# A change to a kernel

A Trainium2 kernel in raw Bass. Each change is traced through the code before it is run; then its result is given, and at the end why.

## The inputs

From the reference program:

~~~python
D_MODEL = 1024
BATCH = 1
SEQ = 512
DEPTH = 1
DEC_BATCH = 8
DEC_SEQ = 4
PAST_LEN = 4096
PAGE_SIZE = 128
HEAD_DIM = 64
Q_BLOCK = 128
NSA_HEADS = 8
NSA_KV_GROUPS = 2
NSA_HPG = NSA_HEADS // NSA_KV_GROUPS
CMP_LEN = 32
CMP_STRIDE = 16
CMP_HIDDEN = 2 * HEAD_DIM
SLC_LEN = 64
SLC_TOPN = 16
SLC_Q_BLOCK = 64
NSA_WIN = 512
FORCE_BONUS = 1.0e4
RWKV_HEADS = 8
RWKV_W = RWKV_HEADS * HEAD_DIM
R_DECAY = 64
R_ICLR = 64
R_GATE = 128
SHIFT_W = 3 * RWKV_W + R_DECAY + R_ICLR + R_GATE
GN_EPS = 64e-5
DIL_CONFIGS = ((128, 1), (512, 4), (2048, 16))
DIL_HPG = 4
DIL_HEADS = DIL_HPG * len(DIL_CONFIGS)
DIL_W = DIL_HEADS * HEAD_DIM
FF_HIDDEN = -(-8 * D_MODEL // (3 * 256)) * 256
NSA_Q = NSA_HEADS * HEAD_DIM
NSA_KV = 2 * NSA_KV_GROUPS * HEAD_DIM
NSA_GATE = 3 * NSA_HEADS
IN_SPLITS = (NSA_Q, NSA_KV, NSA_KV, NSA_KV, NSA_GATE, SHIFT_W, DIL_W, DIL_W, DIL_W, 3 * D_MODEL)
IN_W = sum(IN_SPLITS)
DEEPNORM_ALPHA = (2 * DEPTH) ** 0.25
DEEPNORM_BETA = (8 * DEPTH) ** -0.25
~~~

The reference program's inputs, by name, type and shape:

~~~text
x_prompt: float32 [1, 512, 1024]
x_sample: float32 [8, 4, 1024]
cache_nsa_cmp: float32 [1, 320, 2, 2, 128, 64]
cache_nsa_slc: float32 [1, 320, 2, 2, 128, 64]
cache_nsa_win: float32 [1, 8, 2, 2, 512, 64]
state_rwkv: float32 [1, 8, 8, 64, 64]
state_rwkv_shift: float32 [1, 8, 1, 1792]
cache_dil0: float32 [1, 8, 2, 4, 128, 64]
cache_dil1: float32 [1, 8, 2, 4, 512, 64]
cache_dil2: float32 [1, 8, 2, 4, 2048, 64]
page_table: int32 [8, 32]
c_prompt: float32 [1, 1024]
c_sample: float32 [8, 1024]
w_ada: float32 [1, 1024, 6144]
b_ada: float32 [1, 6144]
w_in: float32 [1, 1024, 8472]
phi_w1: float32 [1, 2, 32, 64, 128]
phi_pe: float32 [1, 2, 32, 64]
phi_w2: float32 [1, 2, 128, 64]
rw_mu: float32 [1, 1792]
rw_w0: float32 [1, 512]
rw_w2: float32 [1, 64, 512]
rw_a0: float32 [1, 512]
rw_a2: float32 [1, 64, 512]
rw_g2: float32 [1, 128, 512]
rw_kk: float32 [1, 512]
rw_ka: float32 [1, 512]
rw_rk: float32 [1, 8, 64]
rw_gn_g: float32 [1, 512]
rw_gn_b: float32 [1, 512]
w_br_a: float32 [1, 512, 1024]
w_br_b: float32 [1, 512, 1024]
w_br_c: float32 [1, 256, 1024]
w_o: float32 [1, 1024, 1024]
ln1_g: float32 [1, 1024]
ln1_b: float32 [1, 1024]
ln2_g: float32 [1, 1024]
ln2_b: float32 [1, 1024]
w_ffn1: float32 [1, 1024, 5632]
w_ffn2: float32 [1, 2816, 1024]
~~~

## The kernel

This version passes the check below. Parts that the changes do not touch are left out, as marked.

~~~python
import math
from contextlib import ExitStack
import numpy as np
import concourse.bass as bass
from concourse import mybir
P = 128
D = 1024
KD = D // P
SEQ = 512
DB, DT = 8, 4
NS = DB * DT
NT = SEQ + NS
HN = NT // 2
HD = 64
# ... lines 15 to 67 left out
        self.eng, self.sem, self.n = eng, sem, 0
# ... lines 69 to 88 left out
        sem, sb, ps = (f(nc, ctx, "ada") for f in (sem_maker, sb_maker, ps_maker))
# ... lines 90 to 194 left out
def modulation_rows(dve, m, turned, t0):
    for j in range(4):
        r = dve.tensor_tensor(m["modT"][:, t0 + 4 * j:t0 + 4 * j + 4, :],
                              turned.rearrange("p (i j c) -> p j i c", i=4, j=4)[:, j, :, 0:1 + DB],
                              m["prm"][:, PROW["b_ada"] + t0 + 4 * j:PROW["b_ada"] + t0 + 4 * j + 4]
                              .unsqueeze(2).to_broadcast([P, 4, 1 + DB]), ALU.add)
    return r
def modulate(dve, chain, out, x, modT, shift, scale):
# ... lines 203 to 208 left out
    chain(dve.tensor_tensor(os, xs, modT[:, scale:scale + KD, 1:9].unsqueeze(3).to_broadcast([P, KD, DB, DT]), ALU.mult))
    chain(dve.tensor_tensor(os, os, modT[:, shift:shift + KD, 1:9].unsqueeze(3).to_broadcast([P, KD, DB, DT]), ALU.add))
# ... lines 211 to 237 left out
        sem, sb, ps = (f(nc, ctx, "inp") for f in (sem_maker, sb_maker, ps_maker))
# ... lines 239 to 297 left out
        elif n in self.gates:
# ... lines 299 to 314 left out
        ident, acc, o = self.m["ident"], self.acc, self.o
# ... lines 316 to 441 left out
        dst = a[f"o_{name}_s"][0].rearrange("b v h t d -> (b v h) (t d)")
# ... lines 443 to 449 left out
    for i, (dst, src) in enumerate(pieces):
# ... lines 451 to 469 left out
class Mixer:
    def __init__(self, nc, a, m, ctx, proj):
        sem, sb, ps = (f(nc, ctx, "rw") for f in (sem_maker, sb_maker, ps_maker))
# ... lines 473 to 490 left out
        self.S = sb("S", [P, 4, HD])
# ... lines 492 to 514 left out
    at = staticmethod(lambda h: (slice((h % 2) * 64, (h % 2) * 64 + 64), h // 2))
# ... lines 516 to 522 left out
    def cols(self, e):
        return slice(SEQ, NT) if e == 0 else slice((e - 1) * P, e * P)
# ... lines 525 to 568 left out
    def prepare_tensor(self, pe):
# ... lines 570 to 576 left out
        for e in range(5):
            w = self.width(e)
            flat = lambda x: x[:, :, 0:w] if e == 0 else x[:, :, :]
            for which in range(2):
# ... lines 581 to 583 left out
                r = slice(64 * which, 64 * which + 64)
# ... lines 585 to 657 left out
    def prepare_vector(self, dve):
# ... lines 659 to 667 left out
        for e in range(5):
            w = self.width(e)
            over = lambda x: x.unsqueeze(2).to_broadcast([P, 4, w])
# ... lines 671 to 684 left out
            for j, n in enumerate((12, 13, 4, 5, 6, 7, 0, 1, 2, 3, 8, 9, 10, 11)):
                if e and j in (0, 2, 6, 10):
                    if j:
                        yield self.e_at(e, 0.1 * j)
                    g = slice(n, n + (4 if j else 2))
# ... lines 690 to 702 left out
            for f in range(4) if e else (slice(0, 4),):
# ... lines 704 to 748 left out
    def chunk_tensor(self, pe):
        pos, at = self.pos, self.at
        half = (slice(0, CH), slice(CH, P))
        pL, pY = self.blocks(self.B[:, 0]), self.blocks(self.B[:, 1])
        for t in range(4):
            kkf, rr = self.kkf[:, t % 2], self.rr[:, t % 2]
            for n, (lhs, rhs) in enumerate(((self.bb, kkf), (kkf, self.bb), (self.kp, kkf), (self.bb, rr), (self.kp, rr))):
# ... lines 756 to 761 left out
                for h in range(8):
                    p, f = at(h)
                    for c in range(2):
                        tc = slice(c * CH, (c + 1) * CH)
# ... lines 766 to 806 left out
    def chunk_vector(self, dve):
# ... lines 808 to 810 left out
        mask = lambda n: masks[:, n:n + 1, :].to_broadcast([P, 8, CH])
        mask4 = lambda n: masks[:, n:n + 1, :].unsqueeze(1).to_broadcast([P, 2, 4, CH])
# ... lines 813 to 848 left out
    def state_tensor(self, pe):
        pos, at, C, S = self.pos, self.at, self.C, self.S
        hc = lambda h: slice(h * HD, (h + 1) * HD)
        pc = lambda h: slice(pos(h) * HD, (pos(h) + 1) * HD)
        for c in range(NCH):
# ... lines 854 to 857 left out
            cb = slice((c % 2) * 64, (c % 2) * 64 + 64)
# ... lines 859 to 901 left out
    def state_scalar(self, act):
        c = Chain(act, self.sach)
        nc, C = self.nc, self.C
        for n in range(NCH):
            cb = slice((n % 2) * 64, (n % 2) * 64 + 64)
# ... lines 907 to 919 left out
    def state_vector(self, dve):
        C, S = self.C, self.S
# ... lines 922 to 924 left out
        for c in range(NCH):
            t = c // 2
            cb = slice((c % 2) * 64, (c % 2) * 64 + 64)
# ... lines 928 to 934 left out
            dve.tensor_tensor(S[:, :, :], S[:, :, :], self.gam[:, t % 2, :, c % 2:c % 2 + 1].to_broadcast([P, 4, HD]), ALU.mult).then_inc(self.sk, 1)
# ... lines 936 to 1012 left out
class SampleRecurrence:
# ... lines 1014 to 1017 left out
        self.S = sb("sS", [P, self.HR, HD])
# ... lines 1019 to 1026 left out
        st, HR = self.a["state_rwkv"][0].rearrange("b h i j -> (b h) i j"), self.HR
# ... lines 1028 to 1035 left out
    def vector(self, dve, start, pace):
        B = [P, self.HH, HD]
        over_i = lambda x: x.unsqueeze(1).to_broadcast(B)
        over_j = lambda x: x.unsqueeze(2).to_broadcast(B)
        c = Chain(dve, self.ch)
        for t in range(DT):
            r, d, k, kk, b = (self.q[t][:, j, :] for j in range(5))
            for i in range(2):
                at = start + pace * (2 * t + i)
                half = slice(i * self.HH, (i + 1) * self.HH)
# ... lines 1046 to 1080 left out
        sem, sb = (f(nc, ctx, "rws") for f in (sem_maker, sb_maker))
# ... lines 1082 to 1103 left out
class Compression:
# ... lines 1105 to 1108 left out
        sem, sb, ps = (f(nc, ctx, "cmp") for f in (sem_maker, sb_maker, ps_maker))
# ... lines 1110 to 1197 left out
    def tensor(self, pe):
# ... lines 1199 to 1216 left out
        def hidden(w):
# ... lines 1218 to 1222 left out
            for q in range(16):
                lo, hi = self.w1l[:, c // 2, q, :], self.w1h[:, c // 2, q, :]
                x = slice(q // 8, q // 8 + nw)
# ... lines 1226 to 1275 left out
    def keep_at(self, w):
        s, c = self.work[w]
        for k in range(self.mark[w], self.read(w)):
            h, kq = (k - self.mark[w]) // 2, (k - self.mark[w]) % 2
            yield (k, (slice(None), w % 2, slice(kq * 4, kq * 4 + 4), slice(h * P, h * P + self.rows(h))),
# ... lines 1281 to 1309 left out
    def vector(self, dve):
# ... lines 1311 to 1315 left out
        ch(dve.tensor_tensor(pt[:, :], pt[:, :], self.lane[:, 0:1].to_broadcast([P, 2 * DB]), ALU.add))
# ... lines 1317 to 1331 left out
        def result(w):
# ... lines 1333 to 1337 left out
            if v == 0:
                gp = slice(g * HD, (g + 1) * HD)
# ... lines 1340 to 1374 left out
class Dilated:
# ... lines 1376 to 1378 left out
    def __init__(self, nc, a, m, ctx, cmp):
        sem, sb = (f(nc, ctx, "sdi") for f in (sem_maker, sb_maker))
# ... lines 1381 to 1391 left out
        self.st = sb("st", [P, 6, 3, DT])
        self.four = sb("four", [DT, NS + P])
        self.oo = cmp.dbias[:, :, :].rearrange("p g n -> p (g n)")[:, 0:DT * HD].rearrange("p (t d) -> p t d", t=DT)
        self.tmp = m["ocT"][:, :, :].rearrange("p k t -> p (k t)")[:, 0:1024]
        (self.fl, self.qtr, self.qk, self.qd, self.loaded, self.sx, self.ex, self.ch, self.fin, self.ft, self.used, self.jch, self.qsp, self.zeroed,
         self.low, self.turned, self.least, self.top, self.wx, self.parts, self.whole) = (
            sem(n) for n in ("fl", "qtr", "qk", "qd", "loaded", "sx", "ex", "ch", "fin", "ft", "used", "jch", "qsp", "zeroed",
# ... lines 1399 to 1483 left out
    def scalar(self, act):
        nc, s, st = self.nc, self.s, self.st
        for g in range(3):
# ... lines 1487 to 1490 left out
            i.then_inc(self.ex, 1)
# ... lines 1492 to 1494 left out
    def vector(self, dve):
        cmp, m = self.cmp, self.m
        q, qt, s, st, o, oo, new = self.q, self.qt, self.s, self.st, self.o, self.oo, self.new
# ... lines 1498 to 1500 left out
        dve.tensor_copy(self.pick.rearrange("p t (b s) -> p t b s", s=4),
                        m["ident"][0:NS, 0:NS].rearrange("p (b t) -> p t b", t=DT).unsqueeze(3).to_broadcast([NS, DT, DB, 4])).then_inc(self.qk, 1)
# ... lines 1503 to 1512 left out
        ident = m["ident"][:, :].rearrange("p (j n) -> p j n", n=4)
        c(dve.tensor_reduce(self.tmp[:, 0:NS], ident, AX, ALU.add))
        c(dve.tensor_copy(self.quad[:, :].rearrange("p (j n) -> p j n", n=4), self.tmp[:, 0:NS].unsqueeze(2).to_broadcast([P, NS, 4])))
        over_n = lambda x, n: x.unsqueeze(1).to_broadcast([P, n, DT, HD])
        over_t = lambda x, n: x.unsqueeze(2).to_broadcast([P, n, DT, HD])
        over_d = lambda x, n: x.unsqueeze(3).to_broadcast([P, n, DT, HD])
# ... lines 1519 to 1537 left out
        for i, (g, v, p) in enumerate(self.order):
# ... lines 1539 to 1543 left out
            for j, (y, k, n) in enumerate(pieces):
# ... lines 1545 to 1549 left out
                if v == 1 and p == 0 and j == 0:
                    dve.wait_ge(self.ex, g + 1)
# ... lines 1552 to 1575 left out
        c(dve.tensor_tensor(o[:, :, :, :], o[:, :, :, :], st[:, 4, :, :].unsqueeze(3).to_broadcast([P, 3, DT, HD]), ALU.mult))
# ... lines 1577 to 1580 left out
        for h in range(4):
            r = slice((h % 2) * HD, (h % 2) * HD + HD)
            dve.tensor_copy(m["ocT"][r, h // 2, SEQ:NT].rearrange("p (b t) -> p b t", t=DT),
                            cmp.pK[0:HD, 0, 0:P].rearrange("p (t h b) -> p h b t", t=DT, h=4)[:, h])
    def join(self, dve):
        st, u = self.st, self.JOIN
# ... lines 1587 to 1590 left out
        dve.tensor_copy(self.four[:, NS:].rearrange("p (j n) -> p j n", n=4), self.four[:, 0:NS].unsqueeze(2).to_broadcast([DT, NS, 4])).then_inc(self.least, 1)
        yield u + 2.5
        dve.wait_ge(self.turned, 2)
        dve.tensor_tensor(st[:, 3], self.side(u + 1)[:, 0:DT].unsqueeze(1).to_broadcast([P, 3, DT]), st[:, 0], ALU.subtract).then_inc(self.top, 1)
        yield u + 3.05
        dve.wait_ge(self.wx, 1)
        dve.wait_ge(self.ex, 3)
# ... lines 1598 to 1602 left out
        c(dve.tensor_tensor(st[:, 4], st[:, 3], st[:, 1, 2:3, :].to_broadcast([P, 3, DT]), ALU.mult))
# ... lines 1604 to 1631 left out
def trunk(nc, a, m):
    BR = (("w_br_b", "obT", 4, 1), ("w_br_a", "oaT", 4, 0), ("w_br_c", "ocT", 2, 2))
# ... lines 1634 to 1637 left out
    raw = [("A", 0), ("A", 1), ("O", 0), ("A", 2)] + [x for n in range(2, KD) for x in ((("A", n + 1),) if n + 1 < KD else ()) + (("O", n - 1),)] + [("O", KD - 1)]
# ... lines 1639 to 1642 left out
    with ExitStack() as ctx:
        sem, sb, ps = (f(nc, ctx, "trk") for f in (sem_maker, sb_maker, ps_maker))
# ... lines 1645 to 1655 left out
        hh, hl = sb("hh", [P, KD, NT], F32R), sb("hl", [P, KD, NT], F32R)
# ... lines 1657 to 1661 left out
        oa, ob, oc = (flat(m[n][:, :, :]) for n in ("oaT", "obT", "ocT"))
# ... lines 1663 to 1680 left out
        prm, modT, ident = m["prm"], m["modT"], m["ident"]
# ... lines 1682 to 1701 left out
        def slot(r):
            kind, i = raw[r]
            return i % 2 if kind == "A" else 2 if kind == "O" else i % 3
        def wait_raw(eng, r):
            if r == 0:
                eng.wait_ge(m["w0_in"], 16 * 3)
            else:
                eng.wait_ge(loaded[slot(r)], 16 * sum(3 if raw[j][0] == "A" else 1 for j in range(1, r + 1) if slot(j) == slot(r)))
        def raw_rows(r):
            return m["w0"][:, :] if r == 0 else w[:, slot(r), :]
        def taken(eng, r):
            kind, i = raw[r]
            if kind == "A":
                eng.wait_ge(wlow, i + 1)
            elif kind == "O":
# ... lines 1717 to 1723 left out
        def pair(x, i):
# ... lines 1725 to 1729 left out
        def piece(i):
            shape = dict(k=KD) if i < N1 else dict(k=2)
            return tuple(pair(x, i).rearrange("p (k n) -> p k n", **shape) for x in (True, False))
# ... lines 1733 to 1735 left out
        def chunk(p):
            k0, k1 = XP[p], (XP + (NB,))[p + 1]
            at = 0
            for _, src, nk, _ in BR:
                if k0 < at + nk:
                    return slice(k0, k1), m[src][:, k0 - at:k1 - at, :]
# ... lines 1742 to 1751 left out
        with nc.Block() as block:
            @block.sync
            def _(sp):
                def load(r):
                    kind, i = raw[r]
                    s = slot(r)
                    before = [j for j in range(1, r) if slot(j) == s]
                    if before:
                        taken(sp, before[-1])
                    if kind == "A":
                        branch_weights(sp, a, w[:, s, :], i, loaded[s])
                        return
                    if kind == "O":
# ... lines 1765 to 1788 left out
                for n in range(2, KD):
                    gate(n, 0)
                    if n + 1 < KD:
                        load(at_raw[("A", n + 1)])
# ... lines 1793 to 1844 left out
            def _(pe):
                def gate_rows(first, bank):
                    for k in range(KD):
                        o = pz[:, bank + k // 4, (k % 4) * P:(k % 4 + 1) * P]
                        i = pe.matmul(o, modT[:, first + k, 0:1].to_broadcast([P, P]), ident[:, :], start=True, stop=True)
# ... lines 1850 to 1856 left out
                for n in range(KD):
# ... lines 1858 to 1862 left out
                    for b, (_, src, nk, _) in enumerate(BR):
# ... lines 1864 to 1872 left out
                        for k in range(nk):
                            if n == 0 and at + k in XP:
                                pe.wait_ge(xlow, XP.index(at + k) + 1)
                            c = slice((at + k) * P, (at + k + 1) * P)
# ... lines 1877 to 1893 left out
                def projected(t, k, c):
                    tc = slice(t * P, (t + 1) * P)
# ... lines 1896 to 1925 left out
                def half(i, h):
                    hi, lo = piece(i)
                    c0, c1 = SPLIT_AT[h:h + 2]
                    c = slice(c0, c1)
# ... lines 1930 to 1951 left out
                def tokens(i, t):
                    c, p = (i - N1) // (NF // 2), (i - N1) % (NF // 2)
                    hi, lo = piece(i)
                    tc = slice(t * P, (t + 1) * P)
# ... lines 1956 to 1960 left out
                def samples(i):
                    c, p = (i - N1) // (NF // 2), (i - N1) % (NF // 2)
                    r = slot(at_raw[("F", i)])
# ... lines 1964 to 2008 left out
            def _(act):
                c = Chain(act, ach)
                def weights(n, c0=0):
                    r = at_raw[("A", n)]
# ... lines 2013 to 2119 left out
            def _(dve):
                c = Chain(dve, ch)
                def weights(n, c0=0):
                    r = at_raw[("A", n)]
                    dve.wait_ge(whigh, n + 1)
                    split_low(dve, wl[:, n % 2, c0:], raw_rows(r)[:, c0:], wh[:, n % 2, c0:]).then_inc(wlow, 1)
                def widen(dst, first):
                    dve.tensor_copy(dst.rearrange("p k (b t) -> p k b t", t=DT),
                                    modT[:, first:first + KD, 1:9].unsqueeze(3).to_broadcast([P, KD, DB, DT])).then_inc(widened, 1)
# ... lines 2129 to 2160 left out
                over = lambda n: prm[:, PROW[n]:PROW[n] + KD].unsqueeze(2).to_broadcast([P, KD, 1 + DB])
# ... lines 2162 to 2176 left out
                def split(i):
# ... lines 2178 to 2183 left out
                    c(split_high(dve, pair(True, i), raw_rows(r)[:, 0:D]))
                    split_low(dve, pair(False, i), raw_rows(r)[:, 0:D], pair(True, i)).then_inc(wsplit, 1)
# ... lines 2186 to 2189 left out
                def statistics(e):
                    x = yb[e % 3][0:tok(e)]
                    dve.wait_ge(xin, 16 * (e + 1))
                    for cc in range(2):
                        h = slice(cc * 512, (cc + 1) * 512)
# ... lines 2195 to 2213 left out
                def modulated_low(e):
                    if e == 0:
                        dve.wait_ge(tt, 1)
                        xs = turned_s.rearrange("p k (b t) -> p k b t", t=DT)
                        of_seq = lambda t: modT[:, t * KD:(t + 1) * KD, 1:9].unsqueeze(3).to_broadcast([P, KD, DB, DT])
# ... lines 2219 to 2224 left out
                    tc = slice(ROWS[e] * P, (ROWS[e] + 1) * P)
# ... lines 2226 to 2266 left out
                def residual(e, cc, o):
                    q = slice(0, tok(e))
# ... lines 2269 to 2274 left out
                def outcome(n, e):
                    q = slice(0, tok(e))
# ... lines 2277 to 2310 left out
def prompt_attention(nc, a, m):
    SA = slopes(GRP * HPG)
    SC = slopes(12)
    units = []
    for qt in range(4):
        for n in (0, 2):
            units += [(qt, "A", (n, HPG + n + 1)), (qt, "A", (n + 1, HPG + n))]
    units += [(qt, "C", (h, h + 1)) for qt in range(4) for h in (0, 2)]
    NU = len(units)
# ... lines 2320 to 2325 left out
    with ExitStack() as ctx:
        sem, sb, ps = (f(nc, ctx, "pat") for f in (sem_maker, sb_maker, ps_maker))
        sb("early", [P, 6 * 1024 + 128])
        early = m["R"][:, :, :, :].rearrange("p i h n -> p (i h n)")
        qA = early[:, 0:2048].rearrange("p (n t) -> p n t", n=HPG)
        kA = early[:, 2048:3072].rearrange("p (i t) -> p i t", i=2)
        vA = early[:, 3072:4096].rearrange("p (i k c) -> p i k c", i=2, k=4)
        dist = early[:, 4096:6144].rearrange("p (n t) -> p n t", n=4)
        distc = early[:, 6144:6272].rearrange("p (n k) -> p n k", n=4)
        qC = sb("qC", [P, 6, SEQ])
        kC = sb("kC", [P, 6, SEQ])
        vC = sb("vC", [P, 4, 768])
        s_own = sb("s", [P, NSLOT - 4, 2, SEQ])
        s_hT = m["hT"][:, :, :].rearrange("p k t -> p (k t)")[:, 0:4 * 2 * SEQ].rearrange("p (i h t) -> p i h t", i=4, h=2)
        pT = sb("pT", [P, NPT, 2, SEQ])
        st = sb("st", [P, 4, 3, 3, 2])
        tot = sb("tot", [P, 4, 2, 2])
        pS = ps("pS", [P, 2, 2, 512])
        pX = ps("pX", [P, 2, 512])
        pO = ps("pO", [P, 512])
        pM = ps("pM", [P, 512])
        wada = m["ringA"]
        mm = sb("mm", [P, 2, 512])
        loadedC, qs, sc, added, topped, ex, weighed, scaled, tr, ka, kd, pv, okept, ch = (
# ... lines 2350 to 2355 stand in the diff
            return s_hT[:, i] if i < 4 else s_own[:, i - 4]
        def item(w):
            qt, kind, heads = units[w // 3]
            return qt, kind, heads, w % 3
        def keys(w):
            qt, kind, _, b = item(w)
            if kind == "A" and b == 0:
                return 0, NC_P
            k0 = max(0, qt - 1) if kind == "C" and b == 0 else 0
            return k0, (qt + 1 - k0) * P
        def width(w):
            return -(-keys(w)[1] // P) * P
        def by_dve(w):
            return w % 3 == 1
        def copied(eng, w):
            n = len([x for x in range(w + 1) if by_dve(x)])
            if n:
                eng.wait_ge(kd, n)
            if w + 1 - n:
                eng.wait_ge(ka, w + 1 - n)
        def score_operands(w, hh):
            qt, kind, heads, b = item(w)
            h = heads[hh]
            k0, n = keys(w)
            r = slice(hh * HD, (hh + 1) * HD)
            qc = slice(qt * P, (qt + 1) * P)
            if kind == "C":
# ... lines 2383 to 2385 left out
        def bias_operands(w, hh):
            qt, kind, heads, b = item(w)
            h = heads[hh]
            k0, n = keys(w)
            if kind == "C":
                return dist[:, 1 + b, (3 - qt + k0) * P:SEQ], SC[4 * b + h]
            return distc[:, qt, 0:NC_P] if b == 0 else dist[:, 0, (3 - qt) * P:SEQ], SA[h]
        def value_rows(w, hh):
            qt, kind, heads, b = item(w)
            h = heads[hh]
            k0, n = keys(w)
            if kind == "C":
                c0 = (4 * b + h) * HD
                return [vC[:, k, c0:c0 + HD] for k in range(k0, qt + 1)]
            r = slice(hh * HD, (hh + 1) * HD)
            return [m["vc"][0:NC_P, DB, 0, r]] if b == 0 else [vA[:, b - 1, k, r] for k in range(qt + 1)]
        def place(w, hh):
            _, kind, heads, _ = item(w)
            h = heads[hh]
            c = (hh if kind == "A" else (w // 3) % 2) * P
            return pO[(h % 2) * HD:(h % 2) * HD + HD, c:c + P]
        with nc.Block() as block:
            @block.sync
            def _(sp):
                for l in range(2 * KD):
                    if l >= 4:
                        sp.wait_ge(mstep, l - 3)
                    t = (2 + 2 * (l // KD)) * KD * P
                    sp.dma_start(wada[:, l % 4, :], a["w_ada"][0, l % KD * P:(l % KD + 1) * P, t:t + ADA_W]).then_inc(wl[l % 4], 16)
                    if l == KD - 1:
                        for buf, name in ((qC, "qc"), (kC, "kc")):
                            t = TILE0[name] * P
                            sp.dma_start(buf[:, :, :], a["PT"][t:t + 768, 0:SEQ].rearrange("(n p) t -> p n t", p=P)).then_inc(loadedC, 16)
                        c = TM_COL["vc"]
                        sp.dma_start(vC[:, :, :], a["TM"][0:SEQ, c:c + 768].rearrange("(k p) c -> p k c", p=P)).then_inc(loadedC, 16)
                        sp.dma_start(dist[:, 1:4, :], a["c_dist"][1:4].rearrange("n p k -> p n k")).then_inc(loadedC, 16)
                sample_loads(sp, a, m)
            @block.gpsimd
            def _(pool):
# ... lines 2425 to 2436 stand in the diff
                        window_load(pool, a, m, w - win_at)
            @block.tensor
            def _(pe):
                def score(w):
                    if w >= 2:
                        pe.wait_ge(added, 2 * (w - 1))
                    n = keys(w)[1]
                    for hh in range(2):
                        q, k = score_operands(w, hh)
# ... lines 2446 to 2452 stand in the diff
                    for k in range(-(-n // P)):
                        c = min(P, n - k * P)
                        for hh in range(2):
                            i = pe.transpose(pX[0:c, hh, k * P:(k + 1) * P], slot(w)[:, hh, k * P:k * P + c], m["ident"][:, :])
                    i.then_inc(tr, 1)
                def values(w):
                    copied(pe, w)
                    if w % 6 == 0 and w:
                        pe.wait_ge(okept, w // 6)
                    vs = [value_rows(w, hh) for hh in range(2)]
                    for k in range(len(vs[0])):
                        for hh in range(2):
                            v = vs[hh][k]
# ... lines 2466 to 2471 stand in the diff
                        if l == KD:
                            pe.wait_ge(mread, 1)
                        pe.wait_ge(wl[l % 4], 16 * (l // 4 + 1))
                        modulation_step(pe, pM[:, :], m["cT"], wada[:, l % 4, :], l % KD).then_inc(mstep, 1)
                    if i in turn_at:
                        n = turn_at.index(i)
                        pe.wait_ge(mevac, n + 1)
                        modulation_turn(pe, pM[:, :], mm[:, n], m["ident"]).then_inc(mturned, 1)
                    if i < NW:
                        if i == 0:
                            pe.wait_ge(m["pat_in"], 16 * 6)
                        elif i == 48:
                            pe.wait_ge(qs, 1)
                        score(i)
# ... lines 2486 to 2491 stand in the diff
                def exps(w):
                    _, kind, _, b = item(w)
                    u, n = w // 3, keys(w)[1]
                    act.wait_ge(topped, w + 1 if kind == "A" else 3 * u + 3)
                    for hh in range(2):
                        bias = st[:, u % 4, 0, b, hh:hh + 1] if kind == "A" else tot[:, u % 4, 0, hh:hh + 1]
                        i = nc.scalar.activation(slot(w)[:, hh, 0:n], slot(w)[:, hh, 0:n], ACT.Exp, bias=bias, scale=-1.0,
                                                 accum_out=st[:, u % 4, 1, b, hh:hh + 1])
                    i.then_inc(ex, 1)
                for i in range(NW + TURN):
                    if 30 <= i < 42:
                        if i == 30:
                            act.wait_ge(loadedC, NLOADC)
                        h = i - 30
                        x = qC[h % 2 * HD:(h % 2 + 1) * HD, h // 2, :]
                        x = nc.scalar.activation(x, x, ACT.Copy, scale=-HD ** -0.5 / SC[h])
                        if h == 11:
                            x.then_inc(qs, 1)
                    if i + 1 in turn_at:
                        n = turn_at.index(i + 1)
                        act.wait_ge(mstep, KD * (n + 1))
                        nc.scalar.activation(mm[:, n, :], pM[:, :], ACT.Copy).then_inc(mevac, 1)
                    w = i - TURN
                    if w >= 0 and not by_dve(w):
                        if w >= NPT:
                            act.wait_ge(pv, w - NPT + 1)
# ... lines 2518 to 2520 left out
                    if i < NW:
                        if item(i)[1] == "A":
# ... lines 2523 to 2527 left out
            def _(dve):
                c = Chain(dve, ch)
                dve.wait_ge(m["pat_in"], 16 * 6)
                def biased(w):
# ... lines 2532 to 2535 left out
                    _, _, _, b = item(w)
                    for hh in range(2):
                        dm, slope = bias_operands(w, hh)
                        dve.tensor_tensor_reduce(slot(w)[:, hh, 0:n], pS[:, w % 2, hh, 0:n], dm, slope, BIG, ALU.add, ALU.min,
                                                 st[:, w // 3 % 4, 0, b, hh:hh + 1]).then_inc(added, 1)
                def top(w):
                    _, kind, _, b = item(w)
                    u, n = w // 3, keys(w)[1]
                    dve.wait_ge(added, 2 * (w + 1))
                    x = st[:, u % 4, 0, b, :]
                    if kind == "A" and b == 0:
                        i = dve.tensor_scalar(x, x, 1e20, None, ALU.min)
                    if kind == "C" and b == 2:
                        i = dve.tensor_reduce(tot[:, u % 4, 0, :], st[:, u % 4, 0, :, :].rearrange("p b h -> p h b"), AX, ALU.min)
                    if (kind, b) in (("A", 0), ("C", 2)):
                        i.then_inc(topped, 1)
                    else:
                        dve.sem_inc(topped, 1)
                def weights(u):
                    qt, kind, heads = units[u]
# ... lines 2556 to 2561 stand in the diff
                        c(dve.reciprocal(den, den))
                        for hh in range(2):
                            i = dve.tensor_tensor(x[:, :, hh], den[:, :, hh], m["gateP"][:, qt, 3 * heads[hh]:3 * heads[hh] + 3], ALU.mult)
                        c(i)
                        dve.sem_inc(weighed, 1)
                    else:
                        t = tot[:, u % 4, 1, :]
                        c(dve.tensor_reduce(t, den.rearrange("p b h -> p h b"), AX, ALU.add))
                        dve.reciprocal(t, t).then_inc(weighed, 1)
                for i in range(NW + VAL + 1):
                    if i - 1 in turn_at:
                        n = turn_at.index(i - 1)
                        dve.wait_ge(mturned, n + 1)
                        c(modulation_rows(dve, m, pM[:, :], (2 + 2 * n) * KD))
# ... lines 2576 to 2593 stand in the diff
                    w = i - TURN
                    if 0 <= w < NW and by_dve(w):
                        if w >= NPT:
                            dve.wait_ge(pv, w - NPT + 1)
                        r, n = min(keys(w)[1], P), width(w)
                        dve.wait_ge(tr, w + 1)
                        dve.tensor_copy(pT[0:r, w % NPT, :, 0:n], pX[0:r, :, 0:n]).then_inc(kd, 1)
                    if i % 3 == 0 and 1 <= i // 3 <= NU and units[i // 3 - 1][1] == "A":
                        weights(i // 3 - 1)
                    if i % 3 == 1 and 1 <= i // 3 <= NU and units[i // 3 - 1][1] == "C":
                        weights(i // 3 - 1)
def sample_loads(sp, a, m):
    done = m["sna_in"]
    t = TILE0["qa"] * P
    for g in range(GRP):
        sp.dma_start(m["qd"][g * HD:(g + 1) * HD, :, :],
                     a["PT"][t + g * 256:t + (g + 1) * 256, SEQ:NT].rearrange("(n d) t -> d n t", d=HD)).then_inc(done, 16)
        sp.dma_start(m["qx"][(1 - g) * HD:(2 - g) * HD, :, :],
                     a["PT"][t + g * 256:t + (g + 1) * 256, SEQ:NT].rearrange("(n d) t -> d n t", d=HD)).then_inc(done, 16)
    ga = a["GA"][SEQ:NT, :].rearrange("(f b q) (g n r) -> b g f q n r", b=4, q=DT, n=HPG, r=3)
# ... lines 2614 to 2629 left out
    dst = m["ringA"][:, 2 * v + b // 4, :].rearrange("p (b g c) -> p b g c", b=4, g=GRP)[:, b % 4]
    pool.dma_start(dst, a["cache_nsa_win"][0, b, v].rearrange("g (p l) d -> p g (l d)", l=4)).then_inc(m["win_in"][v], 16)
class SampleAttention:
    R = 11
    NK = 8
    def __init__(self, nc, a, m, ctx):
        sem, sb, ps = (f(nc, ctx, "sna") for f in (sem_maker, sb_maker, ps_maker))
# ... lines 2637 to 2654 left out
        self.st = sb("st", [P, 2, 8])
        self.mx, self.sum = sb("mx", [P, 2, 9]), sb("sum", [P, 2, 9])
        self.pK, self.pS, self.pO, self.pM = ps("pK", [P, 3, 512]), ps("pS", [P, 2, 512]), ps("pO", [P, 512]), ps("pM", [P, 2, 512])
        (self.qz, self.qdd, self.biases, self.turned, self.evd, self.eva, self.scored, self.taken, self.cs, self.cx, self.ce, self.cp,
         self.ci, self.cik, self.cg, self.co, self.selected, self.ns, self.wx, self.we, self.wv, self.mxd, self.ex, self.nt, self.nk,
         self.vd, self.fin, self.ft, self.ch, self.kfree, self.vfree, self.wkfree, self.wvfree, self.m0, self.m1, self.a1) = (sem(s) for s in (
             "qz", "qdd", "biases", "turned", "evd", "eva", "scored", "taken", "cs", "cx", "ce", "cp", "ci", "cik", "cg", "co", "selected",
             "ns", "wx", "we", "wv", "mxd", "ex", "nt", "nk", "vd", "fin", "ft", "ch", "kfree", "vfree", "wkfree", "wvfree", "m0", "m1", "a1"))
# ... lines 2663 to 2686 left out
    def slot(self, piece):
        i = self.place[piece] % self.R
        if i >= self.R - 2:
            return self.ringC[i - self.R + 2]
        return self.m["ringA"][:, i] if i < 4 else self.ringB[:, i - 4]
# ... lines 2692 to 2706 left out
    def pool(self, pool):
# ... lines 2708 to 2711 left out
        for i, (x, b, h) in enumerate(self.pieces):
# ... lines 2713 to 2730 left out
            for g in range(GRP):
                pool.indirect_dma_start(out=self.slot((x, b, h))[:, g * 1024:(g + 1) * 1024], out_offset=None, in_=src,
# ... lines 2733 to 2735 left out
        for dst, src in ((self.wbias, self.a["c_wbias"]), (self.base, self.a["c_base"])):
# ... lines 2737 to 2739 left out
    def tensor(self, pe):
        m, QD, KT, pK, pS, pM, ident = self.m, self.QD, self.KT, self.pK, self.pS, self.pM, self.m["ident"]
# ... lines 2742 to 2748 left out
        for x in self.steps:
            if x[0] == "C1":
                pe.wait_ge(self.qdd, 2)
                for g in range(2):
                    for b in range(4):
                        i = pe.matmul(pM[32 * b:32 * b + 32, 0, 256 * g:256 * g + NC_S], QD[:, 4 * g + b, :], m["kcT"][:, 4 * g + b, 0:NC_S], start=True, stop=True)
# ... lines 2755 to 2763 left out
            elif x[0] == "C3":
                self.evacuated(pe, self.turn[("C2", 0)])
                pe.wait_ge(self.m0, 1)
                for g in range(2):
                    for h in range(2):
                        n = min(P, NC_S - h * P)
                        i = pe.matmul(pM[:, 0, g * NBLK:(g + 1) * NBLK], self.pw[0:n, g, h * P:(h + 1) * P], m["ovl"][0:n, h, :], start=(h == 0), stop=(h == 1))
                i.then_inc(self.ci, 1)
                for g in range(2):
                    for b in range(4):
                        for h in range(2):
                            n = min(P, NC_S - h * P)
                            i = pe.matmul(pM[32 * b:32 * b + 32, 1, g * P:(g + 1) * P], self.pw[0:n, g, h * P + 32 * b:h * P + 32 * b + 32], m["vc"][0:n, 4 * g + b, h, :],
                                          start=(h == 0), stop=(h == 1))
                i.then_inc(self.co, 1)
            elif x[0] == "C4":
                pe.wait_ge(self.cik, 1)
                for g in range(2):
                    i = pe.matmul(pM[:, 0, 256 + g * NBLK:256 + (g + 1) * NBLK], m["same"][:, :], self.imp[:, g, :], start=True, stop=True)
                i.then_inc(self.cg, 1)
            elif x[0] == "NS":
                pe.wait_ge(self.m0, 2)
                for g in range(2):
                    for j in range(2):
                        i = pe.matmul(pM[:, 0, 128 + 256 * j + 32 * g + 2:128 + 256 * j + 32 * g + 34], QD[:, 4 * g:4 * g + 4, :].rearrange("p b c -> p (b c)"), m["KN"][:, j, :],
                                      start=True, stop=True)
                i.then_inc(self.ns, 1)
            elif x[0] in ("WK", "K"):
                o = bank(x)
                if x[0] == "WK":
# ... lines 2794 to 2796 left out
                    src = self.slot(("wk", b // 4, 0)).rearrange("p (b g x) -> p b g x", b=4, g=GRP)[:, b % 4]
                    l0 = 0
                else:
# ... lines 2800 to 2803 left out
                    src = self.slot(piece).rearrange("p (g x) -> p g x", g=GRP)
# ... lines 2805 to 2815 left out
            elif x[0] in ("WS", "S"):
# ... lines 2817 to 2824 left out
                for gg in range(GRP):
                    for r in range(2):
                        rp = slice(r * HD, (r + 1) * HD)
# ... lines 2828 to 2832 left out
            elif x[0] == "WX":
# ... lines 2834 to 2843 left out
                pe.transpose(pM[0:NS, 0, g * P:(g + 1) * P], self.sw[:, g, 512:512 + NS], ident[:, :]).then_inc(self.nt, 1)
            elif x[0] == "WV":
# ... lines 2846 to 2851 left out
                v = self.slot(("wv", g, 0)).rearrange("p (b g l d) -> p b l g d", b=4, g=GRP, l=4)
                for j in range(4):
                    for b in range(4):
                        pe.matmul(pM[32 * b:32 * b + 32, 1, 256 + g * P:256 + (g + 1) * P], self.pw[:, g, j * P + 32 * b:j * P + 32 * b + 32], v[:, b, 2 * (j % 2) + j // 2],
                                  start=(j == 0), stop=False)
                pe.matmul(pM[:, 1, 256 + g * P:256 + (g + 1) * P], self.pn[:, g, :], m["VN"][:, 0, :], start=False, stop=True).then_inc(self.wvfree, 1)
            elif x[0] == "X":
                g, c = x[1] // 8, x[1] % 8
                o = bank(x)
                pe.wait_ge(self.ex, x[1] + 1)
# ... lines 2862 to 2864 left out
                if c == 0:
                    pe.wait_ge(self.nk, 2 + g)
                    pe.transpose(pM[0:NS, 0, (2 + g) * P:(3 + g) * P], self.s[:, g, PAST:PAST + NS], ident[:, :]).then_inc(self.nt, 1)
            elif x[0] == "V":
# ... lines 2869 to 2877 left out
                for j in range(4):
                    for b in range(4):
                        rows = self.slot(("V", 4 * g + b, h)).rearrange("p (g l d) -> p l g d", g=GRP, l=16)
# ... lines 2881 to 2893 left out
            elif x[0] == "F":
# ... lines 2895 to 2898 left out
                pe.transpose(pM[:, 1, x[1] * P:(x[1] + 1) * P], self.osum[:, x[1], :], ident[:, :]).then_inc(self.ft, 1)
# ... lines 2900 to 2912 left out
    def scalar(self, act):
        nc = self.nc
        for x in self.steps:
# ... lines 2916 to 2926 left out
            elif x[0] == "X":
# ... lines 2928 to 2931 left out
                r = slice(c * 512, (c + 1) * 512)
                nc.scalar.activation(self.s[:, g, r], self.s[:, g, r], ACT.Exp, bias=self.st[:, g, 5:6], accum_out=self.sum[:, g, c:c + 1]).then_inc(self.ex, 1)
# ... lines 2934 to 2939 left out
    def place_out(self, copy, f, g):
        for n in range(HPG):
            r = slice((n % 2) * HD, (n % 2) * HD + HD)
            src = self.pM[g * HD:(g + 1) * HD, 1, f * P:(f + 1) * P].rearrange("p (b g q n) -> p g n b q", b=4, g=2, q=DT)[:, g, n]
# ... lines 2944 to 2946 left out
    def vector(self, dve):
        m, QD, s, sw, st, mx, selb, gd = self.m, self.QD, self.s, self.sw, self.st, self.mx, self.selb, self.m["gd"]
        pM, pS, score, top, bm = self.pM, self.pS, self.score, self.top, self.bm
# ... lines 2950 to 2952 left out
        for g in range(GRP):
            gp = slice(g * HD, (g + 1) * HD)
# ... lines 2955 to 2957 left out
        for g in range(GRP):
            for r in range(2):
                rp = slice(r * HD, (r + 1) * HD)
# ... lines 2961 to 2964 left out
        def masks(g):
            for h in range(2):
                sel = selb[:, g, 32 * h:32 * h + 32].unsqueeze(1).unsqueeze(3).to_broadcast([P, 4, 32, 4])
                v = lambda y: y.rearrange("p (l j i) -> p l j i", l=4, i=4)
                c(dve.tensor_tensor(v(bm[:, h, :]), v(self.base[:, :]), sel, ALU.add))
        for x in self.steps:
            if x[0] in ("WK", "K", "WX", "X") and not self.by_act(x):
                dst, src = self.keep(dve, x)
                dve.tensor_copy(dst, src).then_inc(self.evd, 1)
                if x[0] == "WX":
                    g = x[1]
                    dve.wait_ge(self.nt, g + 1)
                    dve.tensor_copy(self.pn[:, g, :], pM[0:NS, 0, g * P:(g + 1) * P]).then_inc(self.nk, 1)
            elif x[0] == "C1":
                dve.wait_ge(self.cs, 1)
                for g in range(2):
                    c(dve.tensor_tensor(self.sc_[:, g, :], pM[:, 0, 256 * g:256 * g + NC_S], m["cbias"][:, :], ALU.add))
# ... lines 2982 to 2997 left out
            elif x[0] == "C3":
                dve.wait_ge(self.ci, 1)
                dve.tensor_copy(self.imp[:, :, :], pM[:, 0, 0:2 * NBLK].rearrange("p (g j) -> p g j", g=2)).then_inc(self.cik, 1)
                dve.wait_ge(self.co, 1)
                for g in range(2):
                    i = dve.tensor_scalar(self.osum[:, g, :], pM[:, 1, g * P:(g + 1) * P], gd[:, g, 0:1], None, ALU.mult)
                c(i)
                dve.sem_inc(self.m1, 1)
            elif x[0] == "C4":
                dve.wait_ge(self.cg, 1)
                for g in range(2):
                    c(dve.tensor_tensor(score[:, g, :], pM[:, 0, 256 + g * NBLK:256 + (g + 1) * NBLK], m["forced"][:, :], ALU.add))
# ... lines 3010 to 3018 left out
            elif x[0] == "NS":
                dve.wait_ge(self.ns, 1)
                for g in range(2):
                    o = pM[:, 0, 130 + 32 * g:162 + 32 * g]
                    c(dve.tensor_tensor(sw[:, g, 512:512 + NS], o, m["nb"][:, 0, g, :], ALU.add))
                    dve.tensor_reduce(st[:, g, 2:3], sw[:, g, :], AX, ALU.max, negate=True).then_inc(self.wx, 1)
                    o = pM[:, 0, 386 + 32 * g:418 + 32 * g]
# ... lines 3026 to 3035 left out
            elif x[0] == "S":
# ... lines 3037 to 3042 left out
                r = slice(k * 512, (k + 1) * 512)
# ... lines 3044 to 3049 left out
            elif x[0] == "WV":
# ... lines 3051 to 3054 left out
                c(dve.scalar_tensor_tensor(self.osum[:, g, :], pM[:, 1, 256 + g * P:256 + (g + 1) * P], st[:, g, 4:5], self.osum[:, g, :], ALU.mult, ALU.add))
                dve.sem_inc(self.m1, 1)
            elif x[0] == "F":
                g = x[1]
                dve.wait_ge(self.ex, 8 * g + 8)
# ... lines 3060 to 3066 left out
            if x[0] == "X" and x[1] % 8 == 0:
                g = x[1] // 8
                dve.wait_ge(self.nt, 3 + g)
                dve.tensor_copy(self.pn[:, 2 + g, :], pM[0:NS, 0, (2 + g) * P:(3 + g) * P]).then_inc(self.nk, 1)
# ... lines 3071 to 3092 left out
def build(nc, a):
    with ExitStack() as ctx:
# ... lines 3095 to 3098 left out
            "ident": sb("ident", [P, P]), "headones": sb("headones", [P, P]),
# ... lines 3100 to 3105 left out
        with ExitStack() as mixer:
# ... lines 3107 to 3112 left out
            for name, chunks in (("oaT", 4), ("ocT", 2)):
# ... lines 3114 to 3200 left out
def kernel(**inputs):
# ... lines 3202 to 3208 left out
    for name, v in named.items():
        arrays[f"in_{name}_dram"] = v
        args[name] = nc.dram_tensor(f"in_{name}_dram", v.shape, mybir.dt.from_np(v.dtype), kind="ExternalInput").ap()
    for i, (shape, name) in enumerate(_OUTS):
        args["o_" + name] = nc.dram_tensor(f"out_{i}_dram", shape, F32, kind="ExternalOutput").ap()
# ... lines 3214 to 3218 left out
~~~

## The check

Each version is built for the chip and then run in the instruction-level simulator with its race detector on. The run must end, and the outputs must be finite and agree with the reference within bounds. A version can fail by a data race, a semaphore race, a deadlock, NaN or inf, wrong values, a read of memory that it has not written, or a refusal by the build. The simulator fills memory that was never written with NaN and refuses most reads of bytes that still belong to an earlier tile.

## Change 1, to the kernel above

~~~diff
--- before.py
+++ after.py
@@ -2350,6 +2350,8 @@
             sem(n) for n in ("loadedC", "qs", "sc", "added", "topped", "ex", "weighed", "scaled", "tr", "ka", "kd", "pv", "okept", "ch"))
         wl = [sem(f"wl{i}") for i in range(4)]
         mstep, mevac, mturned, mread = (sem(n) for n in ("mstep", "mevac", "mturned", "mread"))
+        spread, inv_kept = sem("spread"), sem("inv_kept")
+        NA = len([x for x in units if x[1] == "A"])
         NLOADC = 16 * 4
         def slot(w):
             i = w % NSLOT
@@ -2425,12 +2427,13 @@
                 for w in range(NW):
                     qt, kind, heads, b = item(w)
                     u, n = w // 3, keys(w)[1]
-                    if b == 0:
-                        pool.wait_ge(weighed, u + 1)
-                    for hh in range(2):
-                        x = slot(w)[:, hh, 0:n]
-                        i = pool.tensor_scalar(x, x, st[:, u % 4, 2, b, hh:hh + 1] if kind == "A" else tot[:, u % 4, 1, hh:hh + 1], None, ALU.mult)
-                    i.then_inc(scaled, 1)
+                    if kind == "A":
+                        if b == 0:
+                            pool.wait_ge(weighed, u + 1)
+                        for hh in range(2):
+                            x = slot(w)[:, hh, 0:n]
+                            i = pool.tensor_scalar(x, x, st[:, u % 4, 2, b, hh:hh + 1], None, ALU.mult)
+                        i.then_inc(scaled, 1)
                     if w == win_at:
                         pool.wait_ge(mstep, 2 * KD)
                     if win_at <= w < win_at + 2 * DB:
@@ -2446,7 +2449,10 @@
                         i = pe.matmul(pS[:, w % 2, hh, 0:n], q, k, start=True, stop=True)
                     i.then_inc(sc, 1)
                 def turn(w):
-                    pe.wait_ge(scaled, w + 1)
+                    if item(w)[1] == "A":
+                        pe.wait_ge(scaled, w + 1)
+                    else:
+                        pe.wait_ge(ex, w + 1)
                     if w:
                         copied(pe, w - 1)
                     n = keys(w)[1]
@@ -2466,6 +2472,18 @@
                             i = pe.matmul(place(w, hh), v, pT[0:v.shape[0], w % NPT, hh, k * P:(k + 1) * P],
                                           start=(w % 3 == 0 and k == 0), stop=(w % 3 == 2 and k == len(vs[0]) - 1))
                     i.then_inc(pv, 1)
+                def inverse_rows(pair):
+                    u = NA + 2 * pair
+                    pe.wait_ge(weighed, u + 2)
+                    if pair:
+                        pe.wait_ge(inv_kept, pair)
+                    else:
+                        pe.wait_ge(mread, 2)
+                    for x in (u, u + 1):
+                        for hh in range(2):
+                            i = pe.matmul(pM[hh * HD:(hh + 1) * HD, x % 2 * P:(x % 2 + 1) * P],
+                                          tot[:, x % 4, 1, hh:hh + 1].to_broadcast([P, HD]), m["ident"][:, :], start=True, stop=True)
+                    i.then_inc(spread, 1)
                 for i in range(NW + VAL):
                     if i in mod_at:
                         l = mod_at.index(i)
@@ -2486,6 +2504,8 @@
                     if TURN <= i < NW + TURN:
                         turn(i - TURN)
                     if VAL <= i:
+                        if i % 6 == 5 and i >= 3 * NA + 11:
+                            inverse_rows((i - 3 * NA - 11) // 6)
                         values(i - VAL)
             @block.scalar
             def _(act):
@@ -2556,6 +2576,8 @@
                     dve.wait_ge(ex, 3 * u + 3)
                     if u >= 4:
                         dve.wait_ge(tr, 3 * u - 9)
+                    if u >= NA + 4:
+                        dve.wait_ge(spread, (u - NA - 2) // 2)
                     den, x = st[:, u % 4, 1], st[:, u % 4, 2]
                     if kind == "A":
                         c(dve.tensor_scalar(den, den, 1e-30, None, ALU.max))
@@ -2576,18 +2598,26 @@
                         if n:
                             c(dve.tensor_scalar(m["modT"][:, 4 * KD:5 * KD, :], m["modT"][:, 4 * KD:5 * KD, :], 1.0, None, ALU.add))
                         dve.sem_inc(mread, 1)
+                    if i % 6 == 0 and i >= 3 * NA + 12:
+                        pair = (i - 3 * NA - 12) // 6
+                        dve.wait_ge(spread, pair + 1)
+                        dve.tensor_copy(m["ocT"][:, 0:2, pair * P:(pair + 1) * P], pM[:, 0:2 * P].rearrange("p (n t) -> p n t", n=2)).then_inc(inv_kept, 1)
                     w = i - VAL - 1
                     if w >= 0 and w % 6 == 5:
-                        dve.wait_ge(pv, w + 1)
                         qt, kind, heads, _ = item(w)
+                        if kind == "A":
+                            dve.wait_ge(pv, w + 1)
                         qc = slice(qt * P, (qt + 1) * P)
                         o = pO[:, 0:2 * P].rearrange("p (n t) -> p n t", n=2)
                         if kind == "A":
                             n = min(heads) // 2
                             dst = m["oaT"][:, n:n + 3:2, qc]
+                            dve.tensor_copy(dst, o).then_inc(okept, 1)
                         else:
                             dst = m["ocT"][:, 0:2, qc]
-                        dve.tensor_copy(dst, o).then_inc(okept, 1)
+                            dve.wait_ge(inv_kept, (w // 3 - NA + 1) // 2)
+                            dve.wait_ge(pv, w + 1)
+                            dve.tensor_tensor(dst, o, dst, ALU.mult).then_inc(okept, 1)
                     if i < NW:
                         biased(i)
                         top(i)
~~~

### Trace

**Step 1. The hunks.**
1. New semaphores `spread` and `inv_kept`; `NA` counts A units.
2. Pool: C items are no longer scaled; `scaled` rises for A only. The window loads stay.
3. `turn`: C waits on `ex` in place of `scaled`.
4. New `inverse_rows` on PE: reads `tot[:, x % 4, 1]` and `ident`, writes `pM` columns 0:256, increments `spread`.
5. PE loop: calls it at `i % 6 == 5`, from `3 * NA + 11`, inside `if VAL <= i`.
6. `weights`: a `spread` wait for `u >= NA + 4`.
7. DVE loop: copies `pM` into `ocT`, increments `inv_kept`; the C evacuation becomes a multiply by what is in `ocT`.

**Step 2. Constants.** A has 4 query tiles × 4 units, so `NA` = 16. C has 8 units, 16 to 23. `NU` = 24, `NW` = 72, and C items are 48 to 71, agreeing with the `elif i == 48` wait on `qs`. `TURN`, `VAL`, `NSLOT`, `NPT`, `mod_at` and `turn_at` are set in lines left out.

**Step 3. Is the arithmetic equal?** C's exponentials use `tot[:, u % 4, 0]`, the minimum over all three b, so one inverse per head and query covers all three items. `weights` leaves 1/sum in `tot[:, u % 4, 1, hh]`, query on partitions. Before, P was scaled per query row ahead of the transpose; now O is scaled per query column. The matmul gives out[m, n] = sum over k of tot[k] · ident[k, n] = tot[n], on 64 partitions: the inverse repeated down the head's rows. Placement: `place` puts C at rows `(h % 2) * HD` and column `(w // 3) % 2 * P`. Heads are (0,1) or (2,3), so `h % 2` = hh, and unit parity is `x % 2`. The two layouts agree. Each C unit's weights are at most 1 before scaling, so nothing overflows.

**Step 4. Operand rules.** The stationary operand is a `[P, 1]` column with a zero step, the form `gate_rows` also uses. K is 128, M is 64 at start 0 or 64, N is 128 within one bank. All four matmuls have `start=True`. Could a later one damage an earlier one? The Trainium skill's PSUM page says the flag clears bits, not data, and nothing accumulates afterwards. All row tiles are the same full K, so its row-tile collision warning does not apply. On DVE, `tensor_tensor(dst, o, dst, ALU.mult)` has one PSUM input and one SBUF input, within that page's limit of one PSUM tensor. The four outputs fill rows 0:128 × columns 0:256, exactly what the copy reads.

**Step 5. The schedule by hand.** DVE runs `weights(u)` for C at trip 3u + 4: u=16 at 52, 17 at 55, 19 at 61, 20 at 64, 21 at 67, 22 at 70, 23 at 73. PE calls `inverse_rows` at 59, 65, 71, 77 for pairs 0 to 3, wanting `weighed` 18, 20, 22, 24. DVE copies at 60, 66, 72, 78.

The last PE trip is 71 + VAL, the last DVE trip 72 + VAL, so all four exist if VAL is at least 6. The evacuation of w=53 is at trip 54 + VAL and wants `inv_kept` 1; with VAL = 6 that is trip 60, where the copy stands earlier. A smaller VAL would leave DVE waiting on its own later copy. VAL is not printed. The constants 11 and 12 fit VAL = 6 exactly (59 - 6 = 53, the last item of pair 0), but that is an inference.

**Step 6. Does PE trip 59 wait on a DVE trip that waits on PE?** `score(59)` wants `added` 116, done by DVE trip 57. `weighed` 18 comes from `weights(17)` at trip 55; that call's waits are `ex` 54 and `tr` 42, both from earlier items. `spread` is wanted at DVE trip 60, after PE 59. Pair 1 at PE 65 wants `inv_kept` 1 (DVE 60) and `weighed` 20 (DVE 61). DVE 64 wants `spread` 1. DVE 70 and 73 want (22-18)//2 = 2 and (23-18)//2 = 2, from PE 65. Last, PE 77 wants `weighed` 24 (DVE 73) and `inv_kept` 3 (DVE 72). Every edge named here goes backwards in trip number, so no cycle shows.

**Step 7. `pM` against modulation.** Pair 0 waits `mread` 2, which DVE raises after the second `modulation_rows` through `c(...)`. That needs PE's second turn at or before trip 59, since PE would otherwise wait on itself. `turn_at` is unprinted. The pool's window loads need `win_at` at most 56 to fit 16 trips, and they wait for all 16 `mstep`; in the passing code `turn(win_at + 1)` depended on the pool passing that point, so the modulation steps end by about PE trip 57 + TURN at the latest. That leans towards an early finish without proving it. Later pairs: PE overwrites `pM` only after `inv_kept >= pair`, so the DVE read is over. No other printed reader of `pM` remains after `mread` 2, so no bank conflict appears.

**Step 8. `tot` overwritten early?** `weights(20)` writes slot 0, read by pair 0: `spread` 1. Units 22 and 23 write slots 2 and 3, read by pair 1: `spread` 2. Units 18 and 19 are first uses of their inverse slots in C. The reciprocal's own completion carries `weighed`, and PE waits both counts, so `tot` is written before PE reads it. `tot[:, :, 0]` is different bytes; its reuse is behind `ex` 3u+3, waited in `weights`.

**Step 9. Removed waits on the slots.** For C, the pool once read and wrote the slot between ACT and PE. Now PE waits `ex >= w + 1`; ACT alone raises `ex`, once per item on the second head's activation. A items 0 to 47 still raise `scaled` in order, so `scaled >= w + 1` is reachable up to 48. Slot reuse is guarded in lines 2532 to 2535, left out; a wait there on `scaled` would starve, but nothing printed shows one.

**Step 10. The pool running ahead.** Without C waits, the pool may issue window loads sooner. The `mstep` 2·KD wait still covers every PE read of `wada`, the same bytes as `ringA`. `sp`'s loads into it precede those steps. This closes.

**Step 11. `ocT` read-after-write on DVE.** The Vector page warns that a same-engine read-after-write needs a semaphore. The copy raises `inv_kept`; the multiply waits `(w // 3 - NA + 1) // 2`: w=53 gives 1, 59 gives 2, 65 gives 3, 71 gives 4. Each is the copy of its own pair, same `qc` columns (pair = qt). `pv` is waited before reading `pO`, and `okept` keeps its count for PE.

**Step 12. Weighing.** No fault follows from the printed lines. The riskiest access is PE's reuse of `pM`, closed by `pe.wait_ge(mread, 2)` and then `pe.wait_ge(inv_kept, pair)`; the overwriting of `tot` is closed by `dve.wait_ge(spread, (u - NA - 2) // 2)`. The leftover risk is a hang if VAL or `turn_at` does not fit. The forecast is that it passes.

Verdict before the run: it passes the check (chance of passing: 87 in 100).

### Result

The version passed the check. It also gave the right result on a Trainium2 chip.

## Why change 1 passed

A near version failed with a data race:

~~~text
PsumBankConflict: PSUM bank conflict (core 0): DVE READ(pat_pM) and the earlier PE WRITE(pat_pM) both use PSUM bank 7, partitions 0-31, and nothing orders them: the earlier instruction is PE instruction #8129 and engine DVE is only synchronized with PE instructions through #8120.
Prior Instruction I-14266 :  PE Matmult wait:S[pat_weighed]>=19 out=[dt.float32@pat_pM_set+256:[[512, 64], [1, 128]]] in=[dt.float32@ident_set:[[128, 128], [1, 128]], dt.float32@pat_tot_set+10:[[16, 128], [0, 64]]] start_tensor_calc=True stop_tensor_calc=True tile_size=(128, 64) tile_position=(0, 0) 
[cut]
~~~

From that version to this one (the hunks that bear on the fault; one other is left out):

~~~diff
--- before.py
+++ after.py
@@ -2351,5 +2351,5 @@
         wl = [sem(f"wl{i}") for i in range(4)]
         mstep, mevac, mturned, mread = (sem(n) for n in ("mstep", "mevac", "mturned", "mread"))
-        spread = sem("spread")
+        spread, inv_kept = sem("spread"), sem("inv_kept")
         NA = len([x for x in units if x[1] == "A"])
         NLOADC = 16 * 4
@@ -2473,14 +2473,15 @@
                                           start=(w % 3 == 0 and k == 0), stop=(w % 3 == 2 and k == len(vs[0]) - 1))
                     i.then_inc(pv, 1)
-                def inverse_rows(u):
-                    pe.wait_ge(weighed, u + 1)
-                    if u == NA:
+                def inverse_rows(pair):
+                    u = NA + 2 * pair
+                    pe.wait_ge(weighed, u + 2)
+                    if pair:
+                        pe.wait_ge(inv_kept, pair)
+                    else:
                         pe.wait_ge(mread, 2)
-                    elif u >= NA + 4:
-                        pe.wait_ge(okept, u // 2 - 1)
-                    for hh in range(2):
-                        r = slice(hh * HD, (hh + 1) * HD)
-                        c = (u % 4) * P
-                        i = pe.matmul(pM[r, c:c + P], tot[:, u % 4, 1, hh:hh + 1].to_broadcast([P, HD]), m["ident"][:, :], start=True, stop=True)
+                    for x in (u, u + 1):
+                        for hh in range(2):
+                            i = pe.matmul(pM[hh * HD:(hh + 1) * HD, x % 2 * P:(x % 2 + 1) * P],
+                                          tot[:, x % 4, 1, hh:hh + 1].to_broadcast([P, HD]), m["ident"][:, :], start=True, stop=True)
                     i.then_inc(spread, 1)
                 for i in range(NW + VAL):
@@ -2504,6 +2505,6 @@
                         turn(i - TURN)
                     if VAL <= i:
-                        if i % 3 == 2 and i // 3 - 2 >= NA:
-                            inverse_rows(i // 3 - 2)
+                        if i % 6 == 5 and i >= 3 * NA + 11:
+                            inverse_rows((i - 3 * NA - 11) // 6)
                         values(i - VAL)
             @block.scalar
@@ -2598,4 +2599,8 @@
                             c(dve.tensor_scalar(m["modT"][:, 4 * KD:5 * KD, :], m["modT"][:, 4 * KD:5 * KD, :], 1.0, None, ALU.add))
                         dve.sem_inc(mread, 1)
+                    if i % 6 == 0 and i >= 3 * NA + 12:
+                        pair = (i - 3 * NA - 12) // 6
+                        dve.wait_ge(spread, pair + 1)
+                        dve.tensor_copy(m["ocT"][:, 0:2, pair * P:(pair + 1) * P], pM[:, 0:2 * P].rearrange("p (n t) -> p n t", n=2)).then_inc(inv_kept, 1)
                     w = i - VAL - 1
                     if w >= 0 and w % 6 == 5:
@@ -2610,9 +2615,6 @@
                             dve.tensor_copy(dst, o).then_inc(okept, 1)
                         else:
-                            u = w // 3
-                            dve.wait_ge(spread, u - NA + 1)
                             dst = m["ocT"][:, 0:2, qc]
-                            inv = pM[:, (u % 4 - 1) * P:(u % 4 + 1) * P].rearrange("p (n t) -> p n t", n=2)
-                            c(dve.tensor_copy(dst, inv))
+                            dve.wait_ge(inv_kept, (w // 3 - NA + 1) // 2)
                             dve.wait_ge(pv, w + 1)
                             dve.tensor_tensor(dst, o, dst, ALU.mult).then_inc(okept, 1)
~~~

The easiest place to break is `pM`: `[P, 512]` in fp32 is 2 KiB, one bank, written by PE and read by DVE.

The near version gave each of four units its own columns, `c = (u % 4) * P`. The message names the write: `pat_weighed>=19`, `pat_pM_set+256` and `pat_tot_set+10` make it unit 18, slot 2, head 0. For that unit `inverse_rows` waited for `weighed` alone; `okept` was asked only from `u >= NA + 4`. The DVE instruction is not printed; likely it is `c(dve.tensor_copy(dst, inv))` for units 16 and 17, columns 0:256, which waited only `spread` 2. Different columns, same bank, no order.

The rule is the message's, and the Trainium skill's PSUM page says the same: guard by bank × quadrant, not by address. By that page such an overlap would harm a chip run; the near version on a chip is not run.

Here a pair is written together. DVE copies it after `dve.wait_ge(spread, pair + 1)`, and PE writes the next pair only after `pe.wait_ge(inv_kept, pair)`. Pair 0 is kept off the modulation's use of the bank by `pe.wait_ge(mread, 2)`. The late multiply reads the inverse from `ocT` in both versions; what moved out of the evacuation is the copy that reads `pM`.

The trace in hindsight. The forecast was right. Step 7 decided it: "PE overwrites `pM` only after `inv_kept >= pair`" is the order the near version lacked, and step 12 named that access. Recounted: `inverse_rows` at 59, 65, 71, 77 wants `weighed` 18, 20, 22, 24; the evacuations want `inv_kept` 1, 2, 3, 4.

Steps 5 and 7 leaned on the unprinted `VAL` and `turn_at`, and step 9 on the left-out slot guard. The pass settles that none of them hangs or races in this version under the simulator; it does not show that `VAL` is 6. The chip run gave the right result too.

To carry over. When PE starts writing a PSUM bank in rounds that DVE reads back, check that each round's first write waits for the previous read of that bank, even where the columns differ.
